# A change to a kernel

A Trainium2 kernel in Tile for eight cores. Each change is traced through the code before it is run; then its result is given, and at the end why.

## The inputs

From the reference program:

~~~python
D_MODEL = 2048
BATCH = 1
SEQ = 256
DEPTH = 2
GRID_W = 64
POOL_WINDOWS = (2, 4, 8, 16)
POOL_GROUPS = 4
POOL_GROUP_W = D_MODEL // 16
POOL_W = POOL_GROUPS * POOL_GROUP_W
ATT_HEAD_DIM = 128
ATT_HEADS = (D_MODEL - POOL_W) // ATT_HEAD_DIM
ATT_KV_HEADS = 4
ATT_GROUP = ATT_HEADS // ATT_KV_HEADS
Q_W = ATT_HEADS * ATT_HEAD_DIM
KV_W = ATT_KV_HEADS * ATT_HEAD_DIM
Q_BLOCK = 128
ROPE_THETA = 10000.0
AB_IN_W = POOL_W + Q_W + 2 * KV_W
AB_OUT_W = POOL_W + Q_W
MLSTM_HEADS = 8
MLSTM_HEAD_DIM = D_MODEL // MLSTM_HEADS
MLSTM_W = MLSTM_HEADS * MLSTM_HEAD_DIM
MLSTM_CHUNK = 64
C_IN_W = 4 * MLSTM_W + 4 * MLSTM_HEADS
FORGET_BIAS = 3.0
D_FF = 5632
CONV_WIDTH = 3
NORM_EPS = 1e-6
kernel_name = "hybrid_pool_gqa_mlstm_convffn_encoder"
_drawn_inputs = setup_float32
def setup_float32(seed: int = 0) -> dict:
    key = jax.random.key(0)
    ks = jax.random.split(key, 20)
    n_even = (DEPTH + 1) // 2
    n_odd = DEPTH // 2
    f32 = jnp.float32
    def dense(k, shape, fan_in):
        return jax.random.normal(k, shape, f32) * (fan_in ** -0.5)
    def gain(k, shape):
        return 1.0 + 0.02 * jax.random.normal(k, shape, f32)
    x = jax.random.normal(ks[0], (BATCH, SEQ, D_MODEL), f32)
    norm_mix = gain(ks[1], (DEPTH, D_MODEL))
    norm_ffn = gain(ks[2], (DEPTH, D_MODEL))
    w_in_ab = dense(ks[3], (n_even, D_MODEL, AB_IN_W), D_MODEL)
    pool_w = dense(ks[4], (n_even, POOL_GROUPS, POOL_GROUP_W, POOL_GROUP_W), POOL_GROUP_W)
    pool_scale = gain(ks[5], (n_even, POOL_W))
    q_norm = gain(ks[6], (n_even, ATT_HEAD_DIM))
    k_norm = gain(ks[7], (n_even, ATT_HEAD_DIM))
    w_out_ab = dense(ks[8], (n_even, AB_OUT_W, D_MODEL), AB_OUT_W)
    w_in_c = dense(ks[9], (n_odd, D_MODEL, C_IN_W), D_MODEL)
    gate_base = jnp.array([0.0, FORGET_BIAS, 0.0, FORGET_BIAS], f32)[None, :, None]
    b_gate_c = (gate_base + 0.1 * jax.random.normal(ks[10], (n_odd, 4, MLSTM_HEADS), f32)).reshape(
        n_odd, 4 * MLSTM_HEADS
    )
    h_norm_c = gain(ks[11], (n_odd, MLSTM_W))
    w_out_c = dense(ks[12], (n_odd, MLSTM_W, D_MODEL), MLSTM_W)
    w_up = dense(ks[13], (DEPTH, D_MODEL, 2 * D_FF), D_MODEL)
    conv_w = dense(ks[14], (DEPTH, CONV_WIDTH, 2 * D_FF), CONV_WIDTH)
    conv_b = 0.02 * jax.random.normal(ks[15], (DEPTH, 2 * D_FF), f32)
    w_down = dense(ks[16], (DEPTH, D_FF, D_MODEL), D_FF)
    return {
        "x": x,
        "norm_mix": norm_mix,
        "norm_ffn": norm_ffn,
        "w_in_ab": w_in_ab,
        "pool_w": pool_w,
        "pool_scale": pool_scale,
        "q_norm": q_norm,
        "k_norm": k_norm,
        "w_out_ab": w_out_ab,
        "w_in_c": w_in_c,
        "b_gate_c": b_gate_c,
        "h_norm_c": h_norm_c,
        "w_out_c": w_out_c,
        "w_up": w_up,
        "conv_w": conv_w,
        "conv_b": conv_b,
        "w_down": w_down,
    }
def setup_float32(seed=0):
    import zlib
    import numpy as np
    out = dict(_drawn_inputs(seed))
    spreads = {}
    factors = {'pool_scale': 4.151,
     'q_norm': 8.0,
     'k_norm': 8.0,
     'h_norm_c': 23.05,
     'norm_ffn': 3.138,
     'conv_b': 3.208}
    for name, (base, spread) in spreads.items():
        noise = np.random.default_rng([zlib.crc32(name.encode()), seed]).standard_normal(out[name].shape)
        drawn = base * np.exp(spread * noise) if base else spread * noise
        out[name] = jnp.asarray(drawn.astype(out[name].dtype))
    for name, factor in factors.items():
        out[name] = (out[name] * factor).astype(out[name].dtype)
    return out
def setup_inputs():
    return {k: jnp.asarray(v).astype(jnp.bfloat16) for k, v in setup_float32(0).items()}
~~~

## The kernel

This version passes the check below. Parts that the changes do not touch are left out, as marked.

~~~python
import numpy as np
import ml_dtypes
import concourse.bass as bass
import concourse.tile as tile
from concourse import mybir
BF = mybir.dt.bfloat16
F32 = mybir.dt.float32
AF = mybir.ActivationFunctionType
OP = mybir.AluOpType
AX = mybir.AxisListType
ALL = ("core_a", "core_b", "hbm")
GROUPS = [list(range(8))]
S = 256
D = 2048
# ... lines 15 to 24 stand in the diff
        "w_out_c": (None, None, ALL),
        "w_down": (None, None, ALL),
    }
def _tables():
    half, quarter = 64, 32
    inv = (1.0 / (np.float32(10000.0) ** (np.arange(0, half, 2, dtype=np.float32) / np.float32(half)))).astype(np.float32)
# ... lines 31 to 44 left out
    common = np.concatenate(
# ... lines 46 to 70 left out
    return rope.astype(np.float32), common, percore, eye, ag
def kernel(tc, ins, outs):
    nc = tc.nc
    V, A, G, T = nc.vector, nc.scalar, nc.gpsimd, nc.tensor
# ... lines 75 to 77 left out
    d_common = nc.inline_tensor(common_np, name="c_common")
# ... lines 79 to 89 left out
    def st(shape, dt=F32, name=None, **k):
        return sb.tile(shape, dt, name=name, **k)
    b_gath = [st([128, 8, 2, 128], BF, f"gath{c}") for c in range(2)]
# ... lines 93 to 96 left out
    b_al = [
        [st([128, 4, NT[c]] if p_[0] == 10 else [128, 8, len(p_), NT[c]], BF, f"al{i}{c}") for i, p_ in enumerate(PIECES)]
        for c in range(2)
    ]
    cc = es.enter_context(
        tc.collective(
            replica_groups=GROUPS,
            shared_outs=[t[:] for t in (*b_gath, *b_xa, b_xm, *b_sa[0], *b_sa[1], b_sam, *b_al[0], *b_al[1])],
# ... lines 105 to 108 left out
    def send(dst, src, pat="R p a f -> S p R a f", **sizes):
        sem = next(sems)
        kw = dict(sizes=sizes) if sizes else {}
        inc = cc.remote_dma_broadcast_einops(dst, src, remote_sem=sem, repeat=pat, **kw)
        cc.wait_inc(sem, inc, acquire=[dst])
    es0 = ExitStack()
    s0 = es0.enter_context(tc.sbuf_pool(name="s0", bufs=1))
    def s0t(shape, dt=F32, name=None, tag=None):
        return s0.tile(shape, dt, name=name, **(dict(tag=tag) if tag else {}))
# ... lines 118 to 124 stand in the diff
        if len(stream) > 16 + WINDOW:
            tc.add_manual_dep(
                inst,
# ... lines 128 to 133 stand in the diff
            nc.sync.dma_start(out=o_, in_=i_)
    onesb = st([128, 128], BF, "onesb")
    V.memset(onesb[:], 1.0)
    onesf = st([128, 128], F32, "onesf")
    V.memset(onesf[:], 1.0)
    mhalf = st([128, 8], F32, "mhalf")
    V.memset(mhalf[:], -0.5)
    def rsqrt(o, i, n):
        G.tensor_tensor(o, i, mhalf[:, 0:n], OP.pow)
    def warm(n):
        p = ps([128, 128], name="warm")
        for i in range(n):
            T.matmul(p[:], lhsT=onesb[:], rhs=onesb[:], start=i == 0, stop=i == n - 1)
    idb = st([128, 128], BF, "idb")
    idf = st([128, 128], F32, "idf")
    x_sb = [s0t([128, 2, 1024], BF, f"x_sb{h}", tag=f"x_sb{h}") for h in range(2)]
    A.dma_start(out=idb[:], in_=d_idb[:, :])
    stg0 = s0t([16, 128], BF, "stg0")
    def load_x(i):
        nc.sync.dma_start(
            out=x_sb[i // 2][:, :, 512 * (i % 2) : 512 * (i % 2) + 512],
            in_=ins["x"][0, :, 512 * i : 512 * i + 512].rearrange("(t p) d -> p t d", p=128),
        )
    load_x(0)
    nc.sync.dma_start(out=stg0[:], in_=ins["norm_mix"][0, :].rearrange("(k p) -> k p", p=128))
# ... lines 159 to 161 left out
    wab = ins["w_in_ab"]
# ... lines 163 to 166 left out
    cols = [nc.sync.snap(c) for c in (ck, cv_, c0, c1)]
    def sload(dst, src):
        small.append((dst, src))
    rowv = st([1, 544], BF, "rowv")
    sload(rowv[:, 0:128], ins["q_norm"][0:1, :])
    sload(rowv[:, 128:256], ins["k_norm"][0:1, :])
    rope = s0t([128, 2, 2, 128], F32, "rope")
    sload(rope[:].rearrange("p a b c -> p (a b c)"), d_rope[:, :])
    sload(idf[:], d_idf[:, :])
    pc = st([128, 10], F32, "pc")
    sload(pc[:], d_percore[bass.ds(spid * 128, 128), :])
    agm = s0t([128, 2, 256], BF, "agm")
    sload(agm[:], d_ag[bass.ds(spid * 256, 256), :].rearrange("(a p) t -> p a t", p=128))
    eyep = s0t([128, 128], BF, "eyep")
    sload(eyep[:], d_eyep[bass.ds(spid * 128, 128), :])
    pw = s0t([128, 128], BF, "pw")
    sload(pw[:], ins["pool_w"][0, bass.ds(j_s, 1), :, :].rearrange("a c d -> (a c) d"))
    x_own = st([128, 2, 256], BF, "x_own")
    sload(x_own[:], ins["x"][0, :, bass.ds(spid * 256, 256)].rearrange("(a p) d -> p a d", p=128))
    stg1 = st([51, 128], BF, "stg1")
    stg2 = st([44, 128], BF, "stg2")
    sload(stg1[0:2, :], ins["norm_mix"][1, bass.ds(spid * 256, 256)].rearrange("(m p) -> m p", p=128))
    for l in range(2):
        sload(
            stg1[2 + 2 * l : 4 + 2 * l, :],
            ins["norm_ffn"][l, bass.ds(spid * 256, 256)].rearrange("(m p) -> m p", p=128),
        )
    sload(stg1[6:7, :], ins["pool_scale"][0:1, bass.ds(j_s * 128, 128)])
    w_ab = st([128, 16, 512], BF, "w_ab", tag="w16")
    hold, small[:] = list(small), []
    for n in range(16):
        kg, i = (n // 2) % 4, n % 2 + 2 * (n // 8)
        wload(
            w_ab[:, 4 * kg : 4 * kg + 4, 128 * i : 128 * i + 128],
            wab[0, 512 * kg : 512 * kg + 512, bass.ds(cols[i], 128)].rearrange("(k p) c -> p k c", p=128),
        )
# ... lines 203 to 209 stand in the diff
        st_, base = ((stg1, 7), (stg2, 0))[l]
        for gv, o in enumerate((gofs, vofs)):
            for j in range(3):
                sload(
                    st_[base + 15 * gv + 5 * j : base + 15 * gv + 5 * j + 5, :],
                    ins["conv_w"][l, j, bass.ds(o, 640)].rearrange("(t c) -> t c", c=128),
                )
            sload(st_[base + 30 : base + 33, 64 * gv : 64 * gv + 64], ins["conv_w"][l, :, bass.ds(o + 640, 64)])
            sload(
                st_[base + 33 + 5 * gv : base + 38 + 5 * gv, :],
# ... lines 220 to 225 stand in the diff
    for j in range(4):
        wload(
            wo0[:, 4 * j : 4 * j + 3, :],
            ins["w_out_ab"][0, 128 * (4 + 3 * j) : 128 * (7 + 3 * j), :].rearrange("(k p) c -> p k c", p=128),
        )
    wload(
# ... lines 232 to 250 stand in the diff
        rows = ins["w_down"][l, :, :].rearrange("(r q) c -> r q c", q=FS)
        for r in range(8):
            wload(wr[16 * r : 16 * r + 16, :, :], rows[r, 640:704, :].rearrange("(p a) c -> p a c", a=4))
# ... lines 254 to 261 stand in the diff
    T.transpose(p[:], stg0[:], idb[0:16, 0:16])
    g0 = st([128, 16], F32, "g0")
# ... lines 264 to 270 stand in the diff
            for tt in range(2):
                T.transpose(p[:, i, 128 * tt : 128 * tt + 128], x_sb[dg // 4][:, tt, o : o + 128], idb[:])
        for i in range(2):
            dt = 2 * dg + i
            A.activation(xh[:, dt, :], p[:, i, :], AF.Identity, scale=g0[:, dt : dt + 1])
        for i in range(2):
            dt = 2 * dg + i
# ... lines 278 to 286 stand in the diff
    pkv = [ps([128, 256], name=f"kv{tt}") for tt in range(2)]
    pq = [ps([128, 256], name=f"q{tt}") for tt in range(2)]
    def inproj(k, tt, q):
        sl = slice(128 * tt, 128 * tt + 128)
        p, o, n = (pq[tt], 256, 256) if q else (pkv[tt], 0, 128)
        hi = dict(lhsT=xh[:, k, sl], rhs=w_ab[:, k, o : o + 256], skip_group_check=True)
        lo = dict(lhsT=xl[:, k, sl], rhs=w_ab[:, k, o : o + n], skip_group_check=True)
        if k < 15:
            T.matmul(p[:], start=k == 0, stop=False, **hi)
# ... lines 296 to 308 stand in the diff
    def rope_tables(u):
        for tt in range(2):
            gr = rowb[:, 0:128] if u < 2 else rowb[:, 128:256]
            f = 1.0 if u < 2 else sc
            V.scalar_tensor_tensor(cosg[:, tt, u, :], rope[:, 0, tt, :], f, gr, OP.mult, OP.mult)
            for a in range(2):
# ... lines 315 to 323 left out
    V.tensor_tensor(msx[:], ssx[:, 0, :], ssx[:, 1, :], OP.add)
    V.tensor_scalar(msx[:], msx[:], 1.0 / D, EPS, OP.mult, OP.add)
    rsqrt(rx[:], msx[:], 2)
    V.tensor_scalar(msxe[:], msx[:], EPS, None, OP.mult)
    qT = s0t([128, 2, 256], F32, "qT")
    kT = s0t([128, 256], F32, "kT")
    uv = s0t([128, 2, 2, 128], BF, "uv")
    rq = s0t([128, 2, 3], F32, "rq")
    jk = s0t([128, 128], BF, "jk")
    def vw(z):
        return z.rearrange("p (u a c) -> p u a c", a=2, c=32)
    def rope_unit(tt, us, src):
        u0, n = us[0], len(us)
        ssq = s0t([128, n], F32, f"ssq{tt}{n}")
        for u in us:
            A.activation(jk[:], src[:, 128 * (u - u0) : 128 * (u - u0) + 128], AF.Square, accum_out=ssq[:, u - u0 : u - u0 + 1])
        V.tensor_scalar(ssq[:], ssq[:], 1.0 / 128, msxe[:, tt : tt + 1], OP.mult, OP.add)
        rsqrt(rq[:, tt, u0 : u0 + n], ssq[:], n)
        t1 = s0t([128, n, 128], F32, f"t1{tt}{n}")
        t2 = s0t([128, n, 128], F32, f"t2{tt}{n}")
        t1f, t2f = t1[:].rearrange("p u c -> p (u c)"), t2[:].rearrange("p u c -> p (u c)")
        V.tensor_tensor(t1f, src[:, 0 : 128 * n], cosg[:, tt, u0 : u0 + n].rearrange("p u c -> p (u c)"), OP.mult)
        for a in range(2):
            V.tensor_tensor(
                vw(t2f)[:, :, a, :],
                vw(src[:, 0 : 128 * n])[:, :, 1 - a, :],
# ... lines 350 to 353 left out
        return t1
    def k_T():
        t1k = []
        for tt in range(2):
            t1 = rope_unit(tt, (2,), pkv[tt])
            V.tensor_scalar(t1[:, 0, :], t1[:, 0, :], rq[:, tt, 2:3], None, OP.mult)
            A.activation(uv[:, tt, 1, :], pkv[tt][:, 128:256], AF.Identity, scale=rx[:, tt : tt + 1])
            t1k.append(t1)
        return t1k
    def kT_pe(t1k):
        p = ps([128, 2, 128], name="kT")
        for tt in range(2):
# ... lines 366 to 399 stand in the diff
    V.tensor_copy(vec[:], p[:])
    w2 = s0t([128, 128], BF, "w2")
# ... lines 402 to 471 stand in the diff
    class Chunk:
        def __init__(self, c, gcol_, n, l, seeded, gnext):
            self.c, self.g, self.n, self.l, self.seeded, self.gnext = c, gcol_, n, l, seeded, gnext
            self.sl = slice(128 * c, 128 * c + 128)
            self.xa, self.sa = b_xa[c], b_sa[l][c]
            self.msg = st([128, 2, 128], BF, f"msg{n}", tag=f"msg{c}")
            self.sq = st([128, 2, 128], BF, f"sq{n}", tag=f"sqb{c}")
        def send_x(self, p):
            self.p = p
            for m in range(2):
                g = vec[:, self.g + m : self.g + m + 1]
                if self.seeded:
                    V.tensor_scalar(self.msg[:, m, :], p[m][:], g, None, OP.mult)
                    A.activation(self.sq[:, m, :], p[m][:], AF.Square)
                else:
                    V.scalar_tensor_tensor(self.msg[:, m, :], p[m][:], g, xrg[:, m, self.sl], OP.mult, OP.add)
            send(self.xa[:], self.msg[:])
            for m in range(2):
                if self.seeded:
                    A.activation(xres[:, m, self.sl], p[m][:], AF.Copy)
                else:
                    V.tensor_tensor(xres[:, m, self.sl], p[m][:], xres[:, m, self.sl], OP.add)
                    A.activation(self.sq[:, m, :], xres[:, m, self.sl], AF.Square)
        def send_stat(self):
            pss = ps([128, 1], name="pss")
            for m in range(2):
                T.matmul(pss[:], lhsT=self.sq[:, m, :], rhs=onesb[:, 0:1], start=m == 0, stop=m == 1)
            ssm = st([128, 1], F32, f"ssm{self.n}", tag=f"ssm{self.c}")
            V.tensor_copy(ssm[:], pss[:])
            send(self.sa[:], ssm[:], "R p f -> S p (R f)")
            if self.gnext is not None:
# ... lines 503 to 505 left out
        def rstd(self):
            ss = st([128, 1], F32, f"ss{self.n}", tag=f"ss{self.c}")
            V.tensor_reduce(ss[:], self.sa[:], AX.X, OP.add)
            V.tensor_scalar(ss[:], ss[:], 1.0 / D, EPS, OP.mult, OP.add)
            self.rc = st([128, 1], F32, f"rc{self.n}", tag=f"rc{self.c}")
            rsqrt(self.rc[:], ss[:], 1)
        def bcast(self):
# ... lines 513 to 519 stand in the diff
            if seed is not None:
                T.matmul(p[:], lhsT=seed[:, c, 128 * m : 128 * m + 128], rhs=idb[:], start=True, stop=False)
            for k in range(16):
                T.matmul(
                    p[:], lhsT=wo[:, k, 128 * m : 128 * m + 128], rhs=src[c][:, k // 2, k % 2, :],
                    start=seed is None and k == 0, stop=k == 15,
# ... lines 526 to 528 left out
        chunks[0].send_x(a)
        b = [one(1, 0)]
        chunks[0].send_stat()
        b.append(one(1, 1))
        chunks[1].send_x(b)
        chunks[0].rstd()
# ... lines 535 to 563 stand in the diff
    def open_ff(l):
        F_.es = ExitStack()
        F_.p = F_.es.enter_context(tc.sbuf_pool(name=f"ff{l}", bufs=1, reuse_waits="tile"))
        F_.tmps = []
        for t in range(11):
            tm = F_.p.tile([128, 258], F32, name=f"tmp{l}_{t}")
            G.memset(tm[:, 0:1], 0.0)
            G.memset(tm[:, 257:258], 0.0)
            F_.tmps.append(tm)
# ... lines 573 to 586 stand in the diff
            elif t < 10:
                c = 10 + 5 * j + t if j < 3 else 33 + t
            else:
                c = 30 + j if j < 3 else 43
            return cvec[:, cbase + c : cbase + c + 1]
        def mm_up(c, t):
            xa = chunks[c].xa
            p = ps([128, 128], name=f"up{l}")
            for k in range(16):
# ... lines 596 to 605 stand in the diff
            tmp, c = F_.tmps[e.t], e.c
            V.tensor_tensor(tmp[:, 1 + 128 * c : 129 + 128 * c], e.p[:], chunks[c].rb[:], OP.mult)
        def st_conv0(e):
            a, n, t = 1 + 127 * e.c, NT[e.c], e.t
            e.y = F_.p.tile([128, 129], F32, name=f"y{l}{e.c}{t}", tag="y", bufs=7)
            A.activation(e.y[:, 0:n], F_.tmps[t][:, a : a + n], AF.Identity, scale=cv(1, t), bias=cv(3, t))
# ... lines 612 to 616 left out
        def st_tanh(e):
            np_, n = (64 if e.t == 10 else 128), NT[e.c]
            e.th = F_.p.tile([128, 129], F32, name=f"th{l}{e.c}{e.t}", tag="th", bufs=3)
            A.activation(e.th[0:np_, 0:n], e.y[0:np_, 0:n], AF.Tanh, scale=0.5)
            if e.t == 10:
                e.yv = F_.p.tile([64, 129], F32, name=f"yvr{l}{e.c}", tag="yvr", bufs=2)
                A.activation(e.yv[:, 0:n], e.y[64:128, 0:n], AF.Copy)
# ... lines 624 to 626 left out
        def st_gate2(e, yv):
            np_, n = (64 if e.t == 10 else 128), NT[e.c]
            V.scalar_tensor_tensor(e.dst, e.y[0:np_, 0:n], 0.5, yv[0:np_, 0:n], OP.mult, OP.mult)
            if e.send is not None:
                i, own = e.send
                if PIECES[i][0] == 10:
                    send(b_al[e.c][i][:], own[:], "R (p a) f -> S (R p) a f", a=4)
                else:
                    send(b_al[e.c][i][:], own[:])
# ... lines 636 to 638 left out
        for c, i in [(c, i) for ch in CHUNKS for c in range(2) for i in ch]:
                pc_ = PIECES[i]
                own = fft([64, NT[c]] if pc_[0] == 10 else [128, len(pc_), NT[c]], BF, f"a{i}{l}{c}", f"a{i}{c}")
                for jx, t in enumerate(pc_):
                    for t_ in (t,) if t == 10 else (t, t + 5):
                        e = Step()
                        e.c, e.t, e.send = c, t_, None
                        if t_ == 10 or t_ < 5:
                            e.dst = own[:] if t == 10 else own[:, jx, :]
                            if jx == len(pc_) - 1:
                                e.send = (i, own)
                        steps.append(e)
# ... lines 651 to 657 stand in the diff
                e.p = mm_up(e.c, e.t)
            if k == 1:
                chunks[1].rstd()
            if k == 3:
                chunks[1].bcast()
# ... lines 663 to 670 left out
            if 0 <= k - 2 < len(steps):
# ... lines 672 to 675 left out
                elif e.t < 5:
# ... lines 677 to 680 left out
        for c in range(2):
            al = b_al[c]
            pm = []
            for m in range(2):
                ms = slice(128 * m, 128 * m + 128)
                p = ps([128, NT[c]], name=f"down{l}")
                ops = []
                for i, pc_ in enumerate(PIECES):
                    if pc_[0] == 10:
                        ops += [(wr[:, a, ms], al[i][:, a, :]) for a in range(4)]
                        continue
                    ops += [(wd[:, r, t, ms], al[i][:, r, jx, :]) for r in range(8) for jx, t in enumerate(pc_)]
                for i, (w_, a_) in enumerate(ops):
                    T.matmul(p[:], lhsT=w_, rhs=a_, start=i == 0, stop=i == len(ops) - 1)
                pm.append(p)
            res.append(out_fn(c, pm))
# ... lines 697 to 700 left out
    def mix_prep():
        gt = top.tile([128, 64, 8], F32, name="gt")
        V.tensor_tensor(
            gt[:], wgr[:].rearrange("p k (g h) -> p (k g) h", h=8), pc[:, 0:8].unsqueeze(1).to_broadcast([128, 64, 8]), OP.mult
        )
        with nc.allow_low_precision(reason="one non-zero term"):
            V.tensor_reduce(wg[:].rearrange("p k g -> p (k g)"), gt[:], AX.X, OP.add)
        p = ps([128, 32], name="bg")
        T.matmul(p[:], lhsT=onesb[0:1, :], rhs=rowv[:, 256:288], start=True, stop=True)
        V.tensor_tensor(bgt[:], p[:].rearrange("p (g h) -> p g h", h=8), pc[:, 0:8].unsqueeze(1).to_broadcast([128, 4, 8]), OP.mult)
        V.tensor_reduce(bgb[:], bgt[:], AX.X, OP.add)
        p = ps([128, 256], name="hnb")
        T.matmul(p[:], lhsT=onesb[0:1, :], rhs=rowv[:, 288:544], start=True, stop=True)
# ... lines 714 to 720 left out
    def mix_send(c, pm):
# ... lines 722 to 724 left out
        sl = slice(127 * c, 127 * c + n)
# ... lines 726 to 728 left out
        send(xm[:, :, :, sl], msg[:])
        for m in range(2):
            V.tensor_tensor(xres[:, m, sl], pm[m][:], xres[:, m, sl], OP.add)
            A.activation(sqm[:, m, sl], xres[:, m, sl], AF.Square)
    def mix_stat():
        pss = ps([128, 2], name="pssm")
        for tt in range(2):
            for m in range(2):
                T.matmul(pss[:, tt : tt + 1], lhsT=sqm[:, m, 128 * tt : 128 * tt + 128], rhs=onesb[:, 0:1], start=m == 0, stop=m == 1)
        V.tensor_copy(ssmm[:], pss[:])
        send(sam[:], ssmm[:], "R p f -> S p R f")
        for m in range(2):
            V.tensor_scalar(xrg[:, m, :], xres[:, m, :], vec[:, 4 + m : 5 + m], None, OP.mult)
    pqk = [[ps([128, 256], name=f"qk{i}{m}") for m in range(2)] for i in range(2)]
    def qk_mm(c, i):
        sl = slice(127 * c, 127 * c + NT[c])
        for m in range(2):
            for k in range(16):
                T.matmul(
# ... lines 748 to 758 stand in the diff
    mx_pool = mxes.enter_context(tc.sbuf_pool(name="mx", bufs=1, reuse_waits="tile"))
    def mt(shape, dt=F32, name=None):
        return mx_pool.tile(shape, dt, name=name)
    A.preload_act_table_set("natural_log_exp_and_others")
    ss = mt([128, 2], F32, "ssm")
    V.tensor_reduce(ss[:], sam[:].rearrange("p r t -> p t r"), AX.X, OP.add)
# ... lines 765 to 769 left out
    pg = ps([128, 2, 4], name="gates")
    for tt in range(2):
# ... lines 772 to 775 left out
    for tt in range(2):
# ... lines 777 to 779 left out
    gv = gates[:].rearrange("p t (d g) -> p t d g", g=2)
    lf = mt([128, 2, 2], F32, "lf")
    l1 = mt([128, 2, 2], F32, "l1")
    A.activation(lf[:], gv[:, :, :, 1], AF.Abs)
    A.activation(lf[:], lf[:], AF.Exp, scale=-1.0)
    A.activation(lf[:], lf[:], AF.Ln, bias=1.0)
    A.preload_act_table_set("exp_and_others")
    V.tensor_scalar(l1[:], gv[:, :, :, 1], 0.0, None, OP.min)
    V.tensor_tensor(lf[:], l1[:], lf[:], OP.subtract)
    pb = ps([128, 256], name="rbm")
    for tt in range(2):
        T.matmul(pb[:, 128 * tt : 128 * tt + 128], lhsT=rc[:, tt : tt + 1].to_broadcast([128, 128]), rhs=idf[:], start=True, stop=True)
    rb = mt([128, 256], F32, "rbm")
    A.activation(rb[:], pb[:], AF.Copy)
    low, lowT = common[:, 0, :], common[:, 1, :]
    pf = ps([128, 2, 2], name="F")
# ... lines 796 to 804 left out
    V.tensor_tensor(ac[:], gv[:, :, :, 0].rearrange("p t d -> p d t"), Fc[:], OP.subtract)
    qk = mt([128, 2, 2, 256], BF, "qk")
    def qk_evict(i):
        for m in range(2):
            V.scalar_tensor_tensor(qk[:, i, m, :], pqk[i][m][:], 1.0 / 16 if i == 0 else 1.0, rb[:], OP.mult, OP.mult)
    qk_evict(0)
    qk_mm(1, 1)
    pab = ps([128, 2, 256], name="aB")
    for d_ in range(2):
        for tt in range(2):
            T.matmul(pab[:, d_, 128 * tt : 128 * tt + 128], lhsT=ac[:, d_, tt : tt + 1].to_broadcast([128, 128]), rhs=idf[:], start=True, stop=True)
# ... lines 816 to 821 left out
    def vo_mm(tt, i, at=None):
        p = ps([128, 256], name="vo")
        for k in range(16):
            if at is not None and k == 11:
                at()
            T.matmul(p[:], lhsT=xs(k, tt), rhs=w_vo[:, k, i, :], start=k == 0, stop=k == 15)
# ... lines 828 to 830 left out
    for d_ in range(2):
        V.tensor_tensor(
            Mk[:, d_], Mr[:, d_, :].rearrange("p (t c) -> p t c", t=2), common[:, 2 + d_, :].unsqueeze(1).to_broadcast([128, 2, 128]), OP.add
        )
    E = mt([128, 2, 2, 256], F32, "E")
    A.activation(E[:, 0, 0, 128:256], Mr[:, 0, 128:256], AF.Exp, scale=-1.0, bias=ac[:, 0, 0:1])
    A.activation(E[:, 1, 1, 0:128], Mr[:, 1, 0:128], AF.Exp, scale=-1.0, bias=ac[:, 1, 1:2])
    for d_ in range(2):
        for s_ in range(2):
            A.activation(E[:, d_, s_, 128 * s_ : 128 * s_ + 128], Mk[:, d_, s_, :], AF.Exp, scale=-1.0, bias=ac[:, d_, s_ : s_ + 1])
    A.activation(va[:, 0, :], pv[0][:], AF.Identity, scale=rc[:, 0:1])
    pm = ps([128, 2, 2], name="M")
    for d_ in range(2):
        for tt in range(2):
            T.matmul(pm[:, d_, tt : tt + 1], lhsT=Mr[0:1, d_, 128 * tt : 128 * tt + 128], rhs=onesf[0:1, 0:1], start=True, stop=True)
    pP = ps([128, 2, 256], name="P")
    for s_ in range(2):
        for m in range(2):
            T.matmul(pP[:, s_, :], lhsT=qk[:, 1, m, 128 * s_ : 128 * s_ + 128], rhs=qk[:, 0, m, :], start=m == 0, stop=m == 1)
    emm = mt([128, 2, 2], F32, "emm")
    V.tensor_tensor(emm[:], Fc[:], pm[:], OP.add)
    A.activation(emm[:], emm[:], AF.Exp, scale=-1.0)
    sc_ = mt([128, 2, 2, 256], BF, "sc")
    rng = {(0, 0): slice(0, 256), (1, 0): slice(0, 128), (1, 1): slice(0, 256), (0, 1): slice(128, 256)}
    for (d_, s_), r_ in rng.items():
        V.tensor_tensor(sc_[:, d_, s_, r_], pP[:, s_, r_], E[:, d_, s_, r_], OP.mult)
    pv.append(vo_mm(1, 0))
    A.activation(va[:, 1, :], pv[1][:], AF.Identity, scale=rc[:, 1:2])
    srcs = {(0, 0): (0,), (0, 1): (0, 1), (1, 0): (0, 1), (1, 1): (1,)}
    pd = ps([128, 2, 2], name="den")
    pns = []
    for tt in range(2):
        for d_ in range(2):
            for i, s_ in enumerate(srcs[d_, tt]):
                T.matmul(
                    pd[:, tt, d_ : d_ + 1], lhsT=sc_[:, d_, s_, 128 * tt : 128 * tt + 128], rhs=onesb[:, 0:1],
                    start=i == 0, stop=i == len(srcs[d_, tt]) - 1,
                )
    for tt in range(2):
        p = ps([128, 2, 256], name="num")
        for d_ in range(2):
            for i, s_ in enumerate(srcs[d_, tt]):
                T.matmul(
                    p[:, d_, :], lhsT=sc_[:, d_, s_, 128 * tt : 128 * tt + 128], rhs=va[:, s_, :],
                    start=i == 0, stop=i == len(srcs[d_, tt]) - 1,
                )
        pns.append(p)
# ... lines 878 to 880 left out
    V.reciprocal(dn[:], dn[:])
    y_all = b_gath
# ... lines 883 to 885 left out
    for tt in range(2):
        A.activation(hs[:, tt, :], pns[tt][:, 0, :], AF.Copy, scale=dn[:, tt, 0:1])
        V.scalar_tensor_tensor(hs[:, tt, :], pns[tt][:, 1, :], dn[:, tt, 1:2], hs[:, tt, :], OP.mult, OP.add)
        jh = mt([128, 256], BF, f"jh{tt}")
        A.activation(jh[:], hs[:, tt, :], AF.Square, accum_out=ssh[:, tt : tt + 1])
        V.tensor_scalar(rh[tt][:], ssh[:, tt : tt + 1], 1.0 / 256, EPS, OP.mult, OP.add)
        rsqrt(rh[tt][:], rh[tt][:], 1)
    for tt in range(2):
        V.scalar_tensor_tensor(hs[:, tt, :], hs[:, tt, :], rh[tt][:, 0:1], hn[:], OP.mult, OP.mult)
    def y_out(tt, p_):
        A.activation(og[:, tt, :], p_[:], AF.Tanh, scale=rch[:, tt : tt + 1])
        yn = mt([128, 256], BF, f"yn{tt}")
        V.scalar_tensor_tensor(yn[:], og[:, tt, :], 1.0, hs[:, tt, :], OP.add, OP.mult)
        p = ps([128, 2, 128], BF, name="yT")
        for m in range(2):
            T.transpose(p[:, m, :], yn[:, 128 * m : 128 * m + 128], idb[:])
        yT = mt([128, 2, 128], BF, f"yT{tt}")
        V.tensor_copy(yT[:], p[:])
        send(y_all[tt][:], yT[:])
# ... lines 905 to 907 left out
    chunks = [Chunk(c, 4, f"f1{c}", 1, False, None) for c in range(2)]
    out_proj(chunks, wo1, y_all, None)
    SPLIT = (((0, 127),), ((127, 65), (192, 64)))
    def final(c, pm):
        for m in range(2):
            sl = slice(127 * c, 127 * c + NT[c])
# ... lines 914 to 919 left out
        else:
            fin_all = b_gath[0][0:np_].rearrange("p r (a m) f -> p r a (m f)", a=1)
        if c:
            V.memset(fin[64:65, 1, :], 0.0)
        for i, (a, n) in enumerate(parts):
            p = ps([128, 256], name="fin")
            for m in range(2):
                T.transpose(p[0:n, 128 * m : 128 * m + 128], xres[:, m, a : a + n], idf[:])
            (V.tensor_copy if i == 0 else A.copy)(fin[0:n, i, :], p[0:n, :])
        send(fin_all, fin[:])
        for i, (a, n) in enumerate(parts):
            (nc.sync if i == 0 else nc.scalar).dma_start(
                out=out[0, a : a + n, :].rearrange("p (r c) -> p r c", c=256), in_=fin_all[0:n, :, i, :]
# ... lines 933 to 938 stand in the diff
~~~

## The check

Each version is built for the chip and then run in the instruction-level simulator with its race detector on. The run must end, and the outputs must be finite and agree with the reference within bounds. A version can fail by a data race, a semaphore race, a deadlock, NaN or inf, wrong values, a read of memory that it has not written, or a refusal by the build. The simulator fills memory that was never written with NaN and refuses most reads of bytes that still belong to an earlier tile. Tile gives a tile its slot at its first write; tiles of one tag take their slots in the order in which the code first writes them, while other ready work may be reordered; a deadlock over slots is found when the kernel is built.

## Change 1, to the kernel above

~~~diff
--- before.py
+++ after.py
@@ -15,10 +15,10 @@
 FS = 704
 EPS = 1e-6
 BIG = 1e30
-WINDOW = 2
+WINDOW = 4
 NT = (127, 129)
 PIECES = ((0, 1), (2, 3), (10,), (4,))
-CHUNKS = ((0,), (1, 2, 3))
+CHUNKS = ((0,), (1,), (2, 3))
 def input_shard_spec():
     return {
         "w_out_ab": (None, None, ALL),
@@ -118,7 +118,7 @@
     def ps(shape, dt=F32, name="ps"):
         return pp.tile(shape, dt, name=name, tag="ps")
     stream, small = [], []
-    def wload(dst, src):
+    def wload(dst, src, after=None):
         ins_ = nc.sync.dma_start(out=dst, in_=src)
         inst = getattr(ins_, "ins", ins_)
         stream.append(inst)
@@ -128,6 +128,10 @@
                 stream[-1 - WINDOW].name,
                 mybir.DependencyInfo(mybir.DependencyClass.Sync, mybir.DependencyReason.DATA),
                 reason="stream window",
+            )
+        if after is not None:
+            tc.add_manual_dep(
+                inst, after.ins.name, mybir.DependencyInfo(mybir.DependencyClass.Sync, mybir.DependencyReason.DATA), reason="exchange first"
             )
         if small:
             o_, i_ = small.pop(0)
@@ -203,7 +207,7 @@
         if n in (1, 3):
             load_x(2 + n // 2)
         if n == 3:
-            small.extend(hold)
+            small.extend(hold[:4])
     gofs = nc.sync.snap(spid * FS)
     vofs = nc.sync.snap(spid * FS + 5632)
     def load_conv(l):
@@ -220,6 +224,7 @@
                 ins["conv_b"][l, bass.ds(o, 640)].rearrange("(t c) -> t c", c=128),
             )
             sload(st_[base + 43 : base + 44, 64 * gv : 64 * gv + 64], ins["conv_b"][l, bass.ds(o + 640, 64)].rearrange("(t c) -> t c", t=1))
+    small.extend(hold[4:])
     sload(rowv[:, 256:288], ins["b_gate_c"][0:1, :])
     load_conv(0)
     wo0 = st([128, 16, 256], BF, "wo0", tag="wo")
@@ -232,19 +237,19 @@
         wo0[:].rearrange("p (j t) c -> p j t c", t=4)[:, :, 3, :],
         ins["w_out_ab"][0, 0:512, :].rearrange("(k p) c -> p k c", p=128),
     )
-    def load_up(l):
-        tiles = []
-        for ch, (a, n, kn) in enumerate(((0, 256, 4), (256, 448, 2))):
-            w = st([128, 16, 2, n], BF, f"wup{ch}", tag=f"wup{ch}")
-            for kg in range(16 // kn):
-                for gv, o in enumerate((gofs, vofs)):
-                    o_ = nc.sync.snap(o + a)
-                    wload(
-                        w[:, kn * kg : kn * kg + kn, gv, :],
-                        ins["w_up"][l, 128 * kn * kg : 128 * kn * (kg + 1), bass.ds(o_, n)].rearrange("(k p) c -> p k c", p=128),
-                    )
-            tiles.append(w)
-        return tiles
+    def load_up(l, ch, after=None):
+        a, n = ((0, 256), (256, 256), (512, 192))[ch]
+        w = st([128, 16, 2, n], BF, f"wup{ch}", tag=f"wup{ch}")
+        for kg in range(4):
+            for o in (gofs, vofs):
+                o_ = nc.sync.snap(o + a)
+                wload(
+                    w[:, 4 * kg : 4 * kg + 4, int(o is vofs), :],
+                    ins["w_up"][l, 512 * kg : 512 * kg + 512, bass.ds(o_, n)].rearrange("(k p) c -> p k c", p=128),
+                    after,
+                )
+                after = None
+        return w
     def load_down(l):
         w = st([128, 8, 5, 256], BF, "wdn", tag="wdn")
         wr = st([128, 4, 256], BF, "wdr", tag="wdr")
@@ -254,8 +259,7 @@
         for r in range(8):
             wload(w[:, r, :, :], rows[r, 0:640, :].rearrange("(t p) c -> p t c", p=128))
         return w, wr
-    wup0 = load_up(0)
-    wdn0 = load_down(0)
+    wup0 = [load_up(0, 0)]
     A.preload_act_table_set("exp_and_others")
     warm(30)
     p = ps([128, 16], BF, name="g0")
@@ -264,7 +268,7 @@
     V.tensor_copy(g0[:], p[:])
     xh = s0t([128, 16, 256], BF, "xh")
     xl = s0t([128, 16, 256], BF, "xl")
-    for dg in range(8):
+    def x_T(dg):
         p = ps([128, 2, 256], BF, name="xT")
         for i in range(2):
             o = 128 * ((2 * dg + i) % 8)
@@ -278,9 +282,6 @@
             V.scalar_tensor_tensor(xl[:, dt, :], p[:, i, :], g0[:, dt : dt + 1], xh[:, dt, :], OP.mult, OP.subtract)
     ssx = s0t([128, 2, 2], F32, "ssx")
     junk = s0t([128, 1024], BF, "junk", tag="junk")
-    for h in range(2):
-        for tt in range(2):
-            A.activation(junk[:], x_sb[h][:, tt, :], AF.Square, accum_out=ssx[:, h, tt : tt + 1])
     msx = s0t([128, 2], F32, "msx")
     rx = s0t([128, 2], F32, "rx")
     msxe = s0t([128, 2], F32, "msxe")
@@ -296,13 +297,22 @@
         T.matmul(p[:, 0:n], start=False, stop=False, **lo)
         if k == 15:
             T.matmul(p[:], start=False, stop=True, **hi)
-    for k in range(16):
-        for tt in range(2):
-            inproj(k, tt, 0)
     rowb = st([128, 256], F32, "rowb")
     prow = ps([128, 256], name="rowb")
-    T.matmul(prow[:], lhsT=onesb[0:1, :], rhs=rowv[:, 0:256], start=True, stop=True)
-    V.tensor_copy(rowb[:], prow[:])
+    x_T(0)
+    x_T(1)
+    for dg in range(8):
+        if dg < 6:
+            x_T(dg + 2)
+        if dg == 6:
+            T.matmul(prow[:], lhsT=onesb[0:1, :], rhs=rowv[:, 0:256], start=True, stop=True)
+            V.tensor_copy(rowb[:], prow[:])
+        for k in (2 * dg, 2 * dg + 1):
+            for tt in range(2):
+                inproj(k, tt, 0)
+    for h in range(2):
+        for tt in range(2):
+            A.activation(junk[:], x_sb[h][:, tt, :], AF.Square, accum_out=ssx[:, h, tt : tt + 1])
     cosg = s0t([128, 2, 3, 128], F32, "cosg")
     sing = s0t([128, 2, 3, 128], F32, "sing")
     sc = 128.0**-0.5
@@ -366,34 +376,91 @@
             T.transpose(p[:, tt, :], t1k[tt][:, 0, :], idf[:])
         V.tensor_copy(kT[:], p[:].rearrange("p t c -> p (t c)"))
     def q_T(tt, t1):
-        p = ps([128, 2, 128], name="qT")
-        for u in range(2):
-            T.transpose(p[:, u, :], t1[:, u, :], idf[:])
-        A.activation(qT[:, 0, 128 * tt : 128 * tt + 128], p[:, 0, :], AF.Copy)
-        V.tensor_copy(qT[:, 1, 128 * tt : 128 * tt + 128], p[:, 1, :])
+        for u in (1, 0):
+            p = ps([128, 128], name="qT")
+            T.transpose(p[:], t1[:, u, :], idf[:])
+            if u:
+                V.tensor_copy(qT[:, u, 128 * tt : 128 * tt + 128], p[:])
+            else:
+                A.activation(qT[:, u, 128 * tt : 128 * tt + 128], p[:], AF.Copy)
     psc = [None, None]
     def scores(tq):
-        p = ps([128, 2, 256], name="scores")
+        psc[tq] = [None, None]
         for h in (1, 0):
-            T.matmul(p[:, h, :], lhsT=qT[:, h, 128 * tq : 128 * tq + 128], rhs=kT[:], start=True, stop=True)
-        psc[tq] = p
+            p = psc[tq][h] = ps([128, 256], name="scores")
+            T.matmul(p[:], lhsT=qT[:, h, 128 * tq : 128 * tq + 128], rhs=kT[:], start=True, stop=True)
     t1k = k_T()
     rope_tables(0)
     rope_tables(1)
     for k in range(12):
         for tt in range(2):
             inproj(k, tt, 1)
+        if k == 9:
+            kT_pe(t1k)
     for k in range(12, 16):
         inproj(k, 0, 1)
-    kT_pe(t1k)
     for k in range(12, 16):
         inproj(k, 1, 1)
     t1q0 = rope_unit(0, (0, 1), pq[0])
+    q_T(0, t1q0)
     A.activation(uv[:, 0, 0, :], pq[0][:, 128:256], AF.Identity, scale=rx[:, 0:1])
-    q_T(0, t1q0)
     t1q1 = rope_unit(1, (0, 1), pq[1])
-    A.activation(uv[:, 1, 0, :], pq[1][:, 128:256], AF.Identity, scale=rx[:, 1:2])
     scores(0)
+    po = [ps([128, 128], name="poolatt") for _ in range(2)]
+    def pool_mm(tq):
+        for s_ in range(2):
+            T.matmul(po[tq][:], lhsT=uv[:, s_, 0, :], rhs=agm[:, s_, 128 * tq : 128 * tq + 128], start=s_ == 0, stop=False)
+    att_all = b_gath
+    att = [st([128, 2, 128], BF, f"att{c}") for c in range(2)]
+    mx = s0t([128, 2, 2], F32, "mx")
+    nm = s0t([128, 2, 2], F32, "nm")
+    sm = s0t([128, 2, 2], F32, "sm")
+    rs = s0t([128, 2, 2], F32, "rs")
+    P = [[s0t([128, 256], BF, f"P{tq}{h}") for h in range(2)] for tq in range(2)]
+    PT = [[s0t([128, 2, 128], BF, f"PT{tq}{h}") for h in range(2)] for tq in range(2)]
+    def row_max(tq, h):
+        V.tensor_reduce(mx[:, tq, h : h + 1], psc[tq][h][:], AX.X, OP.max)
+        V.scalar_tensor_tensor(nm[:, tq, h : h + 1], mx[:, tq, h : h + 1], -1.0, rq[:, tq, h : h + 1], OP.mult, OP.mult)
+    def exps(tq, h):
+        A.activation(
+            P[tq][h][:], psc[tq][h][:], AF.Exp, bias=nm[:, tq, h : h + 1], scale=rq[:, tq, h : h + 1],
+            accum_out=sm[:, tq, h : h + 1],
+        )
+    def normalize(tq, h):
+        V.reciprocal(rs[:, tq, h : h + 1], sm[:, tq, h : h + 1])
+        if h:
+            V.tensor_scalar(P[tq][h][:], P[tq][h][:], rs[:, tq, h : h + 1], pc[:, 9:10], OP.mult, OP.mult)
+        else:
+            V.tensor_scalar(P[tq][h][:], P[tq][h][:], rs[:, tq, h : h + 1], None, OP.mult)
+    def transpose_P(tq, h):
+        p = ps([128, 2, 128], BF, name=f"PT{h}")
+        for s_ in range(2):
+            T.transpose(p[:, s_, :], P[tq][h][:, 128 * s_ : 128 * s_ + 128], idb[:])
+        if h:
+            V.tensor_copy(PT[tq][h][:], p[:])
+        else:
+            A.activation(PT[tq][h][:], p[:], AF.Copy)
+    o1 = [s0t([128, 128], BF, f"o1{tq}") for tq in range(2)]
+    def attend1(tq):
+        for s_ in range(2):
+            T.matmul(po[tq][:], lhsT=uv[:, s_, 1, :], rhs=PT[tq][1][:, s_, :], start=False, stop=s_ == 1)
+        V.tensor_copy(o1[tq][:], po[tq][:])
+    def attend0(tq):
+        pa = ps([128, 128], name="att0")
+        for s_ in range(2):
+            T.matmul(pa[:], lhsT=uv[:, s_, 1, :], rhs=PT[tq][0][:, s_, :], start=s_ == 0, stop=s_ == 1)
+        py = ps([128, 128], name="att1")
+        T.matmul(py[:], lhsT=w2[:], rhs=o1[tq][:], start=True, stop=True)
+        A.activation(att[tq][:, 0, :], pa[:], AF.Copy)
+        V.tensor_scalar(att[tq][:, 1, :], py[:], sc2[:, 0:1], None, OP.mult)
+        send(att_all[tq][:], att[tq][:])
+    row_max(0, 1)
+    q_T(1, t1q1)
+    exps(0, 1)
+    row_max(0, 0)
+    scores(1)
+    exps(0, 0)
+    normalize(0, 1)
     p = ps([128, 7], BF, name="vec")
     T.transpose(p[:], stg1[0:7, :], idb[0:7, 0:7])
     vec = st([128, 7], F32, "vec")
@@ -402,70 +469,24 @@
     V.scalar_tensor_tensor(w2[:], pw[:], pc[:, 8:9], eyep[:], OP.mult, OP.add)
     sc2 = s0t([128, 1], F32, "sc2")
     V.scalar_tensor_tensor(sc2[:], vec[:, 6:7], pc[:, 8:9], pc[:, 9:10], OP.mult, OP.add)
-    poolT = s0t([128, 2, 128], BF, "poolT")
-    def pool_mm():
-        p = ps([128, 2, 128], name="pool")
-        for tq in range(2):
-            for s_ in range(2):
-                T.matmul(p[:, tq, :], lhsT=uv[:, s_, 0, :], rhs=agm[:, s_, 128 * tq : 128 * tq + 128], start=s_ == 0, stop=s_ == 1)
-        A.activation(poolT[:], p[:], AF.Copy)
-    att_all = b_gath
-    att = [st([128, 2, 128], BF, f"att{c}") for c in range(2)]
-    mx = s0t([128, 2, 2], F32, "mx")
-    nm = s0t([128, 2, 2], F32, "nm")
-    sm = s0t([128, 2, 2], F32, "sm")
-    rs = s0t([128, 2, 2], F32, "rs")
-    P = [s0t([128, 2, 256], BF, f"P{tq}") for tq in range(2)]
-    pt = [None, None]
-    PT = [s0t([128, 2, 2, 128], BF, f"PT{tq}", tag=("junk", "PT1")[tq]) for tq in range(2)]
-    def row_max(tq):
-        V.tensor_reduce(mx[:, tq], psc[tq][:], AX.X, OP.max)
-        V.scalar_tensor_tensor(nm[:, tq], mx[:, tq], -1.0, rq[:, tq, 0:2], OP.mult, OP.mult)
-    def exps(tq):
-        for h in (1, 0):
-            A.activation(
-                P[tq][:, h, :], psc[tq][:, h, :], AF.Exp, bias=nm[:, tq, h : h + 1], scale=rq[:, tq, h : h + 1],
-                accum_out=sm[:, tq, h : h + 1],
-            )
-    rsb = [s0t([128, 2, 128], F32, f"rsb{tq}") for tq in range(2)]
-    def transpose_P(tq):
-        pt[tq] = [ps([128, 2, 128], BF, name=f"PT{h}") for h in range(2)]
-        for h in (1, 0):
-            for s_ in range(2):
-                T.transpose(pt[tq][h][:, s_, :], P[tq][:, h, 128 * s_ : 128 * s_ + 128], idb[:])
-        V.tensor_copy(PT[tq][:, 1], pt[tq][1][:])
-        V.reciprocal(rs[:, tq], sm[:, tq])
-        V.tensor_tensor(rs[:, tq, 1:2], rs[:, tq, 1:2], pc[:, 9:10], OP.mult)
-        A.activation(PT[tq][:, 0], pt[tq][0][:], AF.Copy)
-    def attend(tq):
-        pa = [None, None]
-        for h in (1, 0):
-            pa[h] = ps([128, 128], name=f"att{h}")
-            for s_ in range(2):
-                T.matmul(pa[h][:], lhsT=uv[:, s_, 1, :], rhs=PT[tq][:, h, s_, :], start=s_ == 0, stop=s_ == 1)
-        pr_ = ps([128, 2, 128], name="rsb")
-        for h in (1, 0):
-            T.matmul(pr_[:, h, :], lhsT=rs[:, tq, h : h + 1].to_broadcast([128, 128]), rhs=idf[:], start=True, stop=True)
-        A.activation(rsb[tq][:], pr_[:], AF.Copy)
-        o1 = s0t([128, 128], BF, f"o1{tq}")
-        V.tensor_tensor(o1[:], pa[1][:], rsb[tq][:, 1], OP.mult)
-        py = ps([128, 128], name="att1")
-        T.matmul(py[:], lhsT=w2[:], rhs=poolT[:, tq, :], start=True, stop=False)
-        T.matmul(py[:], lhsT=w2[:], rhs=o1[:], start=False, stop=True)
-        V.tensor_tensor(att[tq][:, 0, :], pa[0][:], rsb[tq][:, 0], OP.mult)
-        V.tensor_scalar(att[tq][:, 1, :], py[:], sc2[:, 0:1], None, OP.mult)
-        send(att_all[tq][:], att[tq][:])
-    row_max(0)
-    q_T(1, t1q1)
-    exps(0)
-    pool_mm()
-    scores(1)
-    row_max(1)
-    transpose_P(0)
-    exps(1)
-    attend(0)
-    transpose_P(1)
-    attend(1)
+    A.activation(uv[:, 1, 0, :], pq[1][:, 128:256], AF.Identity, scale=rx[:, 1:2])
+    transpose_P(0, 1)
+    row_max(1, 1)
+    exps(1, 1)
+    normalize(0, 0)
+    transpose_P(0, 0)
+    row_max(1, 0)
+    pool_mm(0)
+    pool_mm(1)
+    attend1(0)
+    exps(1, 0)
+    attend0(0)
+    normalize(1, 1)
+    transpose_P(1, 1)
+    normalize(1, 0)
+    transpose_P(1, 0)
+    attend1(1)
+    attend0(1)
     warm(12)
     xres = st([128, 2, 256], F32, "xres")
     xrg = st([128, 2, 256], F32, "xrg")
@@ -513,7 +534,7 @@
             pb = ps([128, 128], name="rb")
             T.matmul(pb[:], lhsT=self.rc[:].to_broadcast([128, 128]), rhs=idf[:], start=True, stop=True)
             self.rb = st([128, 128], F32, f"rb{self.n}", tag=f"rb{self.c}")
-            A.activation(self.rb[:], pb[:], AF.Copy)
+            return A.activation(self.rb[:], pb[:], AF.Copy)
     def out_proj(chunks, wo, src, seed):
         def one(c, m):
             p = ps([128, 128], name="wout")
@@ -535,29 +556,30 @@
         chunks[1].send_stat()
     chunks = [Chunk(c, 2, f"f0{c}", 0, True, 0) for c in range(2)]
     out_proj(chunks, wo0, att_all, x_own)
-    load_conv(1)
     es0.close()
     top = es.enter_context(tc.sbuf_pool(name="top", bufs=1, reuse_waits="tile"))
     qofs = nc.sync.snap(spid * 256)
-    sload(rowv[:, 288:544], ins["h_norm_c"][0:1, bass.ds(qofs, 256)])
     wgr = st([128, 16, 32], BF, "wgr")
     common = top.tile([128, 4, 128], F32, name="common")
-    sload(common[:].rearrange("p a b -> p (a b)"), d_common[:, :])
-    wload(wgr[:], ins["w_in_c"][0, :, 8192:8224].rearrange("(k p) c -> p k c", p=128))
     w_qk = st([128, 16, 2, 256], BF, "w_qk", tag="w16")
     w_vo = top.tile([128, 16, 2, 256], BF, name="w_vo")
     wo1 = st([128, 16, 256], BF, "wo1", tag="wo")
-    for i in range(4):
+    def load_mixer():
+        load_conv(1)
+        sload(rowv[:, 288:544], ins["h_norm_c"][0:1, bass.ds(qofs, 256)])
+        sload(common[:].rearrange("p a b -> p (a b)"), d_common[:, :])
+        wload(wgr[:], ins["w_in_c"][0, :, 8192:8224].rearrange("(k p) c -> p k c", p=128))
+        for i in range(4):
+            for kg in range(4):
+                wload(
+                    (w_qk, w_vo)[i // 2][:, 4 * kg : 4 * kg + 4, i % 2, :],
+                    ins["w_in_c"][0, 512 * kg : 512 * kg + 512, bass.ds(qofs + 2048 * i, 256)].rearrange("(k p) c -> p k c", p=128),
+                )
         for kg in range(4):
             wload(
-                (w_qk, w_vo)[i // 2][:, 4 * kg : 4 * kg + 4, i % 2, :],
-                ins["w_in_c"][0, 512 * kg : 512 * kg + 512, bass.ds(qofs + 2048 * i, 256)].rearrange("(k p) c -> p k c", p=128),
+                wo1[:, 4 * kg : 4 * kg + 4, :],
+                ins["w_out_c"][0, 512 * kg : 512 * kg + 512, :].rearrange("(k p) c -> p k c", p=128),
             )
-    for kg in range(4):
-        wload(
-            wo1[:, 4 * kg : 4 * kg + 4, :],
-            ins["w_out_c"][0, 512 * kg : 512 * kg + 512, :].rearrange("(k p) c -> p k c", p=128),
-        )
     class FF:
         pass
     F_ = FF()
@@ -573,14 +595,13 @@
     def fft(shape, dt, name, tag):
         return F_.p.tile(shape, dt, name=name, tag=tag)
     open_ff(0)
-    def ffn(l, wup, wdn, chunks, out_fn):
+    def ffn(l, wup, load_rest, chunks, out_fn):
         p = ps([128, 51], BF, name="convw")
         nrow = (51, 44)[l]
         T.transpose(p[:, 0:nrow], (stg1, stg2)[l][:], idb[0:nrow, 0:nrow])
         cvec = st([128, 51], F32, f"cvec{l}", tag="cvec")
         V.tensor_copy(cvec[:, 0:nrow], p[:, 0:nrow])
         cbase = (7, 0)[l]
-        wd, wr = wdn
         def cv(j, t):
             if t < 5:
                 c = 5 * j + t if j < 3 else 33 + t
@@ -596,10 +617,10 @@
                 rhs = xa[:, k // 2, k % 2, :]
                 if t == 10:
                     for gv in range(2):
-                        T.matmul(p[64 * gv : 64 * gv + 64, :], lhsT=wup[1][:, k, gv, 384:448], rhs=rhs, start=k == 0, stop=k == 15)
+                        T.matmul(p[64 * gv : 64 * gv + 64, :], lhsT=wup[2][:, k, gv, 128:192], rhs=rhs, start=k == 0, stop=k == 15)
                 else:
-                    ch = int(t % 5 > 1)
-                    o = 128 * (t % 5 - 2 * ch)
+                    ch = t % 5 // 2
+                    o = 128 * (t % 5 % 2)
                     T.matmul(p[:], lhsT=wup[ch][:, k, t // 5, o : o + 128], rhs=rhs, start=k == 0, stop=k == 15)
             return p
         def st_mult(e):
@@ -651,7 +672,8 @@
         lead = 2
         for k in range(lead):
             steps[k].p = mm_up(0, steps[k].t)
-        chunks[0].bcast()
+        gate_ = chunks[0].bcast()
+        wd, wr = load_rest(gate_)
         for k in range(len(steps) + 3):
             if k + lead < len(steps):
                 e = steps[k + lead]
@@ -748,11 +770,17 @@
                     pqk[i][m][:, sl], lhsT=w_qk[:, k, i, 128 * m : 128 * m + 128], rhs=xm[:, k // 2, k % 2, sl],
                     start=k == 0, stop=k == 15, skip_group_check=True,
                 )
-    ffn(0, wup0, wdn0, chunks, mix_send)
+    def rest0(after):
+        wup0.append(load_up(0, 1, after))
+        wup0.append(load_up(0, 2))
+        wdn = load_down(0)
+        load_mixer()
+        return wdn
+    ffn(0, wup0, rest0, chunks, mix_send)
     qk_mm(0, 0)
     mix_stat()
     qk_mm(0, 1)
-    wup1 = load_up(1)
+    wup1 = [load_up(1, ch) for ch in range(3)]
     wdn1 = load_down(1)
     F_.es.close()
     mxes = ExitStack()
@@ -933,6 +961,6 @@
             )
     mxes.close()
     open_ff(1)
-    ffn(1, wup1, wdn1, chunks, final)
+    ffn(1, wup1, lambda after: wdn1, chunks, final)
     F_.es.close()
     es.close()
~~~

### Trace

1. The diff, in order.
- WINDOW goes from 2 to 4, and CHUNKS is regrouped.
- `wload` takes `after`, adding one manual dependency.
- `small.extend(hold)` becomes `hold[:4]` at n == 3, with `hold[4:]` queued just before the `rowv[:, 256:288]` load.
- `load_up(l, ch, after)` makes one of three tiles: wup0 (256), wup1 (256), wup2 (192).
- Only `load_up(0, 0)` runs early. The rest of w_up, w_down, `load_conv(1)` and the mixer loads move into `rest0`.
- `x_T` is interleaved with the k/v projection, and the `ssx` squares move later.
- `kT_pe` moves to k == 9. Scores, P and PT become per-head tiles, and pool sums accumulate in `po`.
- `bcast` returns its activation, and `ffn` calls `load_rest(gate_)` after it.
- `mm_up` indexes three tiles.

2. WINDOW. The guard is `len(stream) > 16 + WINDOW`, and the target is `stream[-1 - WINDOW]`. At the 21st load the list holds 21 entries, so the target is the load four earlier. It always points backwards, so no cycle arises.

3. CHUNKS. Flattened per channel the groups are (0), (1), (2, 3) for c = 0, 1. Every piece index 0 to 3 occurs once per c, so each `b_al[c][i]` is still sent once.

4. Weight indices. t = 0..4 gives `ch = t % 5 // 2` = 0, 0, 1, 1, 2 and o = 0, 128, 0, 128, 0. Tile 2 is 192 wide: t = 4 takes 0:128 and t = 10 takes 128:192. Column offsets 512 + 128 = 640 agree with the 640:704 remainder. `int(o is vofs)` picks slot 0 for `gofs` and slot 1 for `vofs`, as before.

5. First up products. The lead steps run before `load_rest`. The first group is piece 0, tiles (0, 1), and its first two steps are t = 0 and t = 5. Both have t % 5 = 0, so both use `wup[0]`, already loaded. `rest0` appends tiles 1 and 2 to the same list object `wup0` before the step loop reads them. This place closes.

6. The `after` dependency. `load_up(0, 1, after)` ties its first load to the `bcast` activation. That activation needs chunk 0's statistics and no w_up tile 1 data, so no loop of waits forms.

7. PSUM in the attention part. Is a 2-bank tile or a stuck slot possible? Each new scores tile is [128, 256] F32, 1024 bytes, inside one 2 KiB bank. While scores(1) are written, the live tiles are pq[1], up to two scores of tq 0, two of tq 1 and briefly qT. `exps(0, *)` frees the first scores, and the `uv[:, 1, 0, :]` activation frees pq[1], both ahead of `pool_mm`. `po` takes slots only at its first matmul. The slot count stands in left-out lines, but none of these releases depends on a later slot.

8. Accumulation in `po`. `pool_mm(tq)` starts with s_ == 0 and stops nowhere; `attend1` adds two matmuls with start=False and stops on the last. Each `po[tq]` is its own tile. The Trainium skill's PSUM page says a `first_mm` clears bits over its bank only, so starts for PT or att0 in other banks leave the partial sum alone. The sum is pool plus normalised head 1, then `w2`, the same linear form as the former two matmuls. P is scaled per query partition, which matches the former scaling of output columns by `rs`.

9. Small loads: does each one still get traced before its first reader? `wload` ends with `if small: o_, i_ = small.pop(0)`, one small load per weight load, and nothing else shown drains the list. `hold` counts: rowv twice, rope, idf (4); pc, agm, eyep, pw, x_own (5); stg1 norm_mix 1, norm_ffn 2, pool_scale 1 (4). The total is 13.

10. At n == 3 the first four enter the list. Trips n = 4, 5, 6, 7 pop them; n = 8..15 find the list empty. So rowb, rope and idf are written in time. Then `hold[4:]` queues 9, `b_gate_c` queues 1, and `load_conv(0)` queues per gv: three conv_w, one conv_w tail, one conv_b, one conv_b tail, 6 in all, 12 for both. The list holds 22.

11. Weight loads after that, in program order: `wo0` 4 in the loop and 1 after it; `load_up(0, 0)` 4 × 2 = 8. That makes 13 pops. They take the 9 held entries, `b_gate_c`, and the first three conv entries (gv 0, j = 0, 1, 2). Nine conv entries stay in the Python list. pc, agm, eyep, pw, x_own and stg1 rows 0 to 6 are therefore written before the attention uses them, and the `vec` transpose of `stg1[0:7, :]` closes.

12. Where do the nine go? The next `wload` is in `rest0`, run by `wd, wr = load_rest(gate_)`. The old `wup0 = load_up(0)` with 8 + 16 loads, plus `load_down(0)`, stood before the attention and drained the rest; both are moved away. The mixer loads formerly ahead of `ffn` are also in `rest0`. The printed lines between hold no other weight load.

13. The reader: `ffn` opens with `T.transpose(p[:, 0:nrow], (stg1, stg2)[l][:], idb[0:nrow, 0:nrow])`, nrow = 51 for l = 0. It is traced before `load_rest`. Base 7 puts the three issued entries in rows 7-11, 12-16 and 17-21. Rows 22-36 (gv 1 conv_w), 37-39 (tails) and 40-50 (conv_b and its tail) have no writer traced yet. The later DMAs are traced as overwrites, so dependency tracking makes them follow this read; no schedule can put them first.

14. Consequence. `stg1` rows 22-50 are never-written bytes, filled with NaN. The transpose carries these bytes into its output, so NaN can spread, and `cvec` hands these to conv taps and biases of FFN 0. This is independent of timing.

15. Remaining places: `stg2` for l = 1 is queued in `load_mixer`, and many loads follow it before `ffn(1)`. The two pointer scalars in `normalize`, `rs` and `pc`, are both F32, which the skill's VectorE page requires to match. Neither adds a fault.

16. Forecast: the first fault met, certain on every schedule, is the 51-row transpose of `stg1` reading rows 22-50 before any load writes them. NaN downstream is the consequence of that unwritten read; the read itself is the earlier event.

Verdict before the run: it reads memory that it has not written, or goes out of bounds (chance of passing: 4 in 100).

### Result

The version produced NaN or inf.

~~~text
concourse.bass_interp.WorkerFailure: Worker process crashed during simulation: 1 (exit code 1), 2 (exit code 1), 3 (exit code 1), 4 (exit code 1), 5 (exit code 1), 6 (exit code 1), 7 (exit code 1), 8 (exit code 1)
Worker 1 raised bass_rust.NonfiniteError: convw_836 has 3712 nan elements, 56.86274509803921%
(The other workers' errors are in this exception's `raised`, and on stderr.)
~~~

## Trying a fix

Steps 11 to 14 found this fault. `convw_836` is the [128, 51] transpose output; its 3712 NaN of 6528 elements are 29 × 128, exactly `stg1` rows 22 to 50. The nine entries left in `small` need issuing before `ffn(0, ...)`; weight loads can stay deferred.

~~~diff
--- before.py
+++ after.py
@@ -261,4 +261,7 @@
         return w, wr
     wup0 = [load_up(0, 0)]
+    while small:
+        o_, i_ = small.pop(0)
+        nc.sync.dma_start(out=o_, in_=i_)
     A.preload_act_table_set("exp_and_others")
     warm(30)
~~~

The drain traces all nine conv loads before the 51-row transpose, so it waits for them. `load_mixer` then queues 14 small loads against 21 weight loads of its own, so none is stranded. No tile or space is added. The remaining risk is a second fault that the NaN hid: the gated weight stream, reused tag slots, or a left-out reader of a mixer tile traced before `load_rest`. Chance of passing: 87 in 100.

The patched version passed the check.

The run bears out the count of stranded entries and shows that no further fault stops the simulator; the patched version was not run on a chip. The patch cures the fault: all nine conv loads now have a writer traced before the transpose, and the deferred weight loads stay deferred. It gives up the pairing of small loads with weight loads for those nine. The same loop directly before `ffn(0, wup0, rest0, chunks, mix_send)` is another place in trace order.

## Why change 1 failed

The rule that decides the case is the stated simulator fill: memory that no earlier access in the trace has written holds NaN, which here `T.transpose` carried into `convw`. A queued small load counts as a writer only once a `wload`, or now the drain, issues it.

Before the change 14 entries were queued at that point. The 5 `wo0` loads and the first 9 of the 24 `load_up(0)` loads drained them, so none of them was left before `ffn`.

A chip (not run) would be harmed too: the printed order takes conv taps and biases from bytes not yet loaded.

The trace in hindsight. The forecast was right about the cause; steps 10, 11 and 13 decided it. The verdict named the wrong kind of failure: it forecast an unwritten read as the reported fault, but the transpose passed on the NaN that the simulator fills such bytes with, and the run stopped on the NaN in `convw`, the transpose's output. The read in step 16 is that NaN's source. Step 12 is loose: `load_up(0)` finished draining the list without `load_down(0)`, and the 8 loads of its first tile were not moved away. Step 14's "NaN can spread" does not hold for other columns at that transpose: the count is that of exactly 29 columns, so none spread into the other 22. Step 7 rested on a slot count in left-out lines; the patched version keeps that attention code as change 1 wrote it and passed, which supports the step.

To carry over. Where small loads are issued only alongside other loads, moving those other loads later calls for a recount of queued entries against the loads left before each reader of the small buffers.
